# A change to a kernel

A Trainium2 kernel in raw Bass for eight cores. Each change is traced through the code before it is run; then its result is given, and at the end why.

## The inputs

From the reference program:

~~~python
D_MODEL = 1024
BATCH = 4
SEQ = 4096
DEPTH = 2
D_MIX = D_MODEL
N_MIXERS = 4
D_GROUP = D_MIX // N_MIXERS
HEADS_PER_MIXER = 4
HEAD_DIM = D_GROUP // HEADS_PER_MIXER
CHUNK = 128
CONF_KERNEL = 31
POOL_WINDOWS = (2, 4, 8, 16)
SHORT_KERNEL = 3
N_EXPERTS = 16
N_EXPERT_GROUPS = 4
EXPERTS_PER_GROUP = N_EXPERTS // N_EXPERT_GROUPS
TOP_K = 2
D_EXPERT = 512
D_IN_GMLP = 2 * D_GROUP
D_IN_CONF = 2 * D_GROUP
D_IN_POOL = D_GROUP
D_IN_SCONV = 3 * D_GROUP
D_IN = D_IN_GMLP + D_IN_CONF + D_IN_POOL + D_IN_SCONV
ALPHA = (2 * DEPTH) ** 0.25
BETA = (8 * DEPTH) ** -0.25
LN_EPS = 1e-5
RMS_EPS = 1e-6
kernel_name = "hybrid_gmlp_conformer_pool_shortconv_sharedrouter_moe"
def setup_inputs(seed: int = 0) -> dict:
    key = jax.random.key(seed)
    ks = jax.random.split(key, 24)
    L = DEPTH
    def nrm(k, shape, scale):
        return jax.random.normal(k, shape, jnp.float32) * scale
    return {
        "x": nrm(ks[0], (BATCH, SEQ, D_MODEL), 1.0),
        "w_in": nrm(ks[1], (L, D_MODEL, D_IN), D_MODEL ** -0.5),
        "gm_ln_g": 1.0 + nrm(ks[2], (L, D_GROUP), 0.02),
        "gm_ln_b": nrm(ks[3], (L, D_GROUP), 0.02),
        "gm_w_s": nrm(ks[4], (L, HEADS_PER_MIXER, CHUNK, CHUNK), CHUNK ** -0.5),
        "gm_b_s": 1.0 + nrm(ks[5], (L, HEADS_PER_MIXER, CHUNK), 0.02),
        "cf_dw_w": nrm(ks[6], (L, CONF_KERNEL, D_GROUP), CONF_KERNEL ** -0.5),
        "cf_dw_b": nrm(ks[7], (L, D_GROUP), 0.02),
        "cf_ln_g": 1.0 + nrm(ks[8], (L, D_GROUP), 0.02),
        "cf_ln_b": nrm(ks[9], (L, D_GROUP), 0.02),
        "cf_pw": nrm(ks[10], (L, D_GROUP, D_GROUP), D_GROUP ** -0.5),
        "pool_w": nrm(ks[11], (L, len(POOL_WINDOWS), HEAD_DIM, HEAD_DIM), HEAD_DIM ** -0.5),
        "pool_scale": 1.0 + nrm(ks[12], (L, D_GROUP), 0.02),
        "sc_w": nrm(ks[13], (L, SHORT_KERNEL, D_GROUP), SHORT_KERNEL ** -0.5),
        "mix_norm_g": 1.0 + nrm(ks[14], (L, D_MIX), 0.02),
        "w_o": nrm(ks[15], (L, D_MIX, D_MODEL), BETA * D_MIX ** -0.5),
        "ln1_g": 1.0 + nrm(ks[16], (L, D_MODEL), 0.02),
        "ln1_b": nrm(ks[17], (L, D_MODEL), 0.02),
        "router_w": nrm(ks[18], (D_MODEL, N_EXPERTS), D_MODEL ** -0.5),
        "router_b": nrm(ks[19], (N_EXPERTS,), 0.01),
        "exp_w_gate": nrm(ks[20], (L, N_EXPERTS, D_MODEL, D_EXPERT), D_MODEL ** -0.5),
        "exp_w_up": nrm(ks[21], (L, N_EXPERTS, D_MODEL, D_EXPERT), D_MODEL ** -0.5),
        "exp_w_down": nrm(ks[22], (L, N_EXPERTS, D_EXPERT, D_MODEL), BETA * D_EXPERT ** -0.5),
        "ln2_g": 1.0 + nrm(ks[23], (L, D_MODEL), 0.02),
        "ln2_b": nrm(jax.random.fold_in(ks[23], 1), (L, D_MODEL), 0.02),
    }
~~~

## The kernel

This version passes the check below. Parts that the changes do not touch are left out, as marked.

~~~python
from contextlib import ExitStack
import numpy as np
import concourse.bass as bass
import concourse.mybir as mybir
from concourse.bass_utils import run_bass_kernel_spmd
F32 = mybir.dt.float32
BF16 = mybir.dt.bfloat16
I32 = mybir.dt.int32
U32 = mybir.dt.uint32
ALU = mybir.AluOpType
AF = mybir.ActivationFunctionType
AX = mybir.AxisListType
_DSZ = {F32: 4, BF16: 2, I32: 4, U32: 4}
L = 2
D = 1024
NCORES = 8
SEQ = 4096
TM = 2048
HALO = 128
T = TM + HALO
NT = T // 128
NE = 16
DE = 512
NB = 512
ALPHA = float((2 * L) ** 0.25)
LN_EPS = 1e-5
RMS_EPS = 1e-6
BLOCKS = [(0, 128), (128, 512), (640, 512), (1152, 512), (1664, 384), (2048, 128)]
XW = D + 4
NQ = 24
# ... lines 31 to 33 left out
NROWS = TRASH0 + 128
NPP = 90
PP_DW = 0
PP_DWB = 62
PP_CLG = 64
PP_CLB = 66
PP_PSC = 68
PP_SCW = 70
PP_MG = 76
PP_BS = 82
PP_PG = 86
PAIRS = [(0, 1), (1, 2), (2, 3), (0, 2), (1, 3), (0, 3)]
# ... lines 46 to 48 left out
        def even(t):
            a, b, c = sorted(t)
            return b - a == c - b
        def perms(xs):
            if not xs:
                yield []
            for i in range(len(xs)):
                for rest in perms(xs[:i] + xs[i + 1:]):
                    yield [xs[i]] + rest
# ... lines 58 to 62 left out
POSA, POSB = _pair_positions()
PRE = (0, 1, 2, 5, 7, 9, 11, 13)
TICKS = 38
NPOS = 14
class Buf:
    def __init__(self, handle, dtype, whole):
        self.h = handle
        self.dtype = dtype
        self.whole = whole
        self.entries = {}
# ... lines 73 to 89 left out
    def __init__(self, pool):
        self.pool = pool
        self.seq = None
        self.first = None
        self.last = None
        self.slot = None
        self.left = 0
        self.hist = {}
    def __call__(self, f0=0, f1=None, p0=0, p1=None, fn=None, dt=None):
        pl = self.pool
        if f1 is None:
            f1 = pl.F
        if p1 is None:
            p1 = pl.P
        assert 0 <= f0 < f1 <= pl.F and 0 <= p0 < p1 <= pl.P, (pl.name, f0, f1, p0, p1)
        return Ref(self, p0, p1, f0, f1, fn)
class Ref:
    __slots__ = ("tile", "p0", "p1", "f0", "f1", "fn")
    def __init__(self, tile, p0, p1, f0, f1, fn):
        self.tile = tile
        self.p0 = p0
        self.p1 = p1
        self.f0 = f0
        self.f1 = f1
        self.fn = fn
    def v(self, fn):
        g = self.fn
        return Ref(self.tile, self.p0, self.p1, self.f0, self.f1, fn if g is None else (lambda ap: fn(g(ap))))
    @property
    def box(self):
        t = self.tile.pool
        if t.whole:
            return (0, t.P, 0, t.F * t.esz)
        return (self.p0, self.p1, self.f0 * t.esz, self.f1 * t.esz)
    @property
    def n(self):
        return self.f1 - self.f0
    @property
    def buf(self):
        return self.tile.pool.slots[self.tile.slot]
    @property
    def ap(self):
        a = self.buf.h[self.p0:self.p1, self.f0:self.f1]
        return a if self.fn is None else self.fn(a)
def _ov(a, b):
    return a[0] < b[1] and b[0] < a[1] and a[2] < b[3] and b[2] < a[3]
def _cov(o, i):
    return o[0] <= i[0] and i[1] <= o[1] and o[2] <= i[2] and i[3] <= o[3]
class Op:
    __slots__ = ("E", "fn", "w", "r", "dur", "idx", "npred", "succ", "ready", "kind", "nbytes", "newt", "tiles", "tab",
                 "end", "prio", "engs", "deps", "behind", "sk", "val", "lag")
class Eng:
    def __init__(self, name, eng):
        self.name = name
        self.e = eng
        self.ticket = 0
        self.seen = {}
LAT = 0.14
DMA_BW = {"sp": 0.26e6, "pool": 0.34e6}
DMA_LAT = 2.0
class Prog:
    def __init__(self, nc, st):
        self.nc = nc
        self.st = st
# ... lines 154 to 158 left out
        self.engs = [self.pe, self.act, self.dve, self.pool, self.sp]
        self.ops = []
        self.sems = {}
        for E in self.engs:
            self.sems[E.name] = st.enter_context(nc.semaphore("t_" + E.name))
# ... lines 164 to 166 left out
        for E, n in ((self.sp, 24), (self.pool, 24)):
            for k in range(n):
                key = "d_%s%d" % (E.name, k)
                self.sems[key] = st.enter_context(nc.semaphore(key))
# ... lines 171 to 175 left out
    def sbpool(self, name, n, F, dt=F32, P=128):
        p = Pool(name, P, F, dt)
        for k in range(n):
            h = self.st.enter_context(self.nc.sbuf_tensor("s_%s%d" % (name, k), [P, F], dt))
            p.slots.append(Buf(h, dt, False))
        p.free = [(0.0, k) for k in range(n)]
        return p
    def sb(self, name, F, dt=F32, P=128):
        return Tile(self.sbpool(name, 1, F, dt, P))
    def dram(self, name, parts):
        p = Pool(name, 1, parts, F32)
        p.slots.append(Buf(None, F32, False))
        p.free = [(0.0, 0)]
        return Tile(p)
    def add(self, E, fn, w=(), r=(), dur=0.1, kind="c", nbytes=0, tab=None, deps=()):
        o = Op()
        o.E = E
        o.fn = fn
# ... lines 194 to 256 left out
        for p, ts in pools.values():
# ... lines 258 to 268 left out
    def schedule(self):
# ... lines 270 to 280 left out
        while len(order) < n:
# ... lines 282 to 317 left out
            E = o.E
# ... lines 319 to 386 left out
    def stuck(self, ready):
        out = []
        for E in self.engs:
            for o in sorted(ready[E.name], key=lambda o: o.prio)[:2]:
                out.append((E.name, o.idx, [(t.pool.name, t.seq, t.pool.next_seq, len(t.pool.free)) for t in o.tiles
                                            if t.slot is None]))
        return out
    def region(self, fn, w, r, engs, dur=0.4, E=None):
        o = self.add(E or self.dve, fn, w, r, dur, "r")
        o.engs = engs
        return o
    def _wait(self, E, sk, val):
        if E.seen.get(sk, 0) >= val:
            return
        E.e.wait_ge(self.sems[sk], val)
        E.seen[sk] = val
    def emit(self, order):
        for o in order:
            E = o.E
# ... lines 406 to 429 left out
            if o.kind == "r":
                def wait(engs=o.engs, need=need):
                    for e in engs:
                        for sk, val in need.items():
                            if e.seen.get(sk, 0) < val:
                                e.e.wait_ge(self.sems[sk], val)
                ins = o.fn(wait)
            else:
                for sk, val in need.items():
                    self._wait(E, sk, val)
                ins = o.fn(E.e)
            if dma:
                self.dcount[key] += 16
                ins.then_inc(self.sems[key], 16)
                sk, val = key, self.dcount[key]
            else:
                E.ticket += 1
                ins.then_inc(self.sems[E.name], 1)
                sk, val = E.name, E.ticket
            o.sk, o.val = sk, val
# ... lines 450 to 461 left out
def build(n_layers=L, stop=None):
    nc = bass.Bass("TRN2", target_bir_lowering=False)
    def din(name, shape):
        return nc.dram_tensor(name, list(shape), F32, kind="ExternalInput").ap()
# ... lines 466 to 481 left out
    xs_d = nc.dram_tensor("xs_rows", [NROWS, XW], F32).ap()
    x1_d = nc.dram_tensor("x1_rows", [T, D], F32).ap()
    bw_d = nc.dram_tensor("bw", [L, NE, 3, 128, 2, 2080], BF16).ap()[..., 0:2048]
    out_d = nc.dram_tensor("out", [TM, D], F32, kind="ExternalOutput").ap()
    with ExitStack() as st:
        pg = Prog(nc, st)
        PE, ACT, DVE, POOL, SP = pg.pe, pg.act, pg.dve, pg.pool, pg.sp
        KP = pg.sbpool("k", 11, 4096, BF16)
        XP = pg.sbpool("x", 9, XW)
        FP = pg.sbpool("f", 15, 544)
        HP = pg.sbpool("h", 4, 544, BF16)
        BP = pg.sbpool("b", 2, 1024, BF16)
        TP = pg.sbpool("t", 1, 1024, BF16)
        XO = pg.sbpool("xo", 1, XW)
        GO = pg.sbpool("go", 1, 32)
        CHP = pg.sbpool("ch", 2, 64, BF16)
        GP = pg.sbpool("g", 5, 256)
        GB = pg.sbpool("gb", 2, 256, BF16)
        SMP = pg.sbpool("sm", 10, 32)
        LP = pg.sbpool("lp", 1, 2048)
        RP = pg.sbpool("r", 6, 96)
        RBP = pg.sbpool("rb", 2, 112, BF16)
        PSP = Pool("ps", 128, 512, F32, True)
        PSP.names = []
        for k in range(8):
            h = st.enter_context(nc.psum_tensor("ps%d" % k, [128, 512], F32))
            PSP.slots.append(Buf(h, F32, True))
        PSP.free = [(0.0, k) for k in range(8)]
        IXP = pg.sbpool("ix", 2, 32, U32)
        YP = pg.sbpool("y", 2, 2048, BF16)
        OUTD = pg.dram("outd", 40)
        XSD = pg.dram("xsd", 32)
        SOD = pg.dram("sod", 40)
        ZD = pg.dram("zd", 32)
        BWD = [pg.dram("bwd%d" % l, NE * 3) for l in range(L)]
        cst = pg.sb("cst", 352)
        hm = pg.sb("hm", 2)
        rbb = pg.sb("rbb", NE)
        identb = pg.sb("identb", 128, BF16)
        uppb = pg.sb("uppb", 128, BF16)
# ... lines 522 to 524 left out
        epsr = pg.sb("epsr", 1)
        rwb = pg.sb("rwb", 8 * NE, BF16)
        ppb = pg.sbpool("ppb", 2, NPP)
        bc3p = pg.sbpool("bc3", 1, 768)
        pwbp = pg.sbpool("pwb", 1, 512, BF16)
        pbdp = pg.sbpool("pbd", 1, 256, BF16)
        wmp = pg.sbpool("wm", 1, 512, BF16)
        cntp = pg.sbpool("cnt", 2, NQ)
        gcntp = pg.sbpool("gcnt", 2, 4)
        spm = pg.sb("spm", NT)
        ovi = pg.sbpool("ovi", L, 4, I32)
        nspi = pg.sbpool("nspi", L, 1, I32)
        iota17 = pg.sb("iota17", NT)
        mark = st.enter_context(nc.sbuf_tensor("s_mark", [1, 100 * L], BF16))
        marks = [0]
        rgi = pg.sb("rgi", 20, I32)
        slotf = pg.sb("slotf", NT)
        sloti = pg.sb("sloti", NT, I32)
        tokf = pg.sb("tokf", NQ)
        toki = pg.sb("toki", NQ, I32)
        valid = pg.sb("valid", NQ)
        bound = {n: nc.gpsimd.to_reg(n - 1) for n in (T, TM)}
        identf = cst(0, 128)
        maskT = cst(128, 256)
# ... lines 549 to 551 left out
        invw = lambda j, p0, p1: cst(296 + j, 297 + j, p0, p1)
        iota24 = cst(300, 300 + NQ)
        tokid = lambda i: cst(330 + i, 331 + i)
        ovb = cst(348, 352)
        def bank():
            return Tile(PSP)
        def b16(t, f0, f1):
            return t().v(lambda ap: ap.bitcast(BF16)[:, f0:f1])
        def cols(dst):
            return dst.n
        def mm(out, lhsT, rhs, start, stop, n=None, f32=False):
            n = n or rhs.n
            d = max(n, 200) / 2.2e3 * (4 if f32 else 1)
            pg.add(PE, lambda e: e.matmul(out.ap, lhsT.ap, rhs.ap, start=start, stop=stop), [out], [lhsT, rhs], d)
        def tr(out, in_):
            pg.add(PE, lambda e: e.transpose(out=out.ap, in_=in_.ap, identity=identb().ap), [out], [in_, identb()], 0.106)
        TABS = {AF.Ln: "le", AF.Exp: "le", AF.Silu: "si"}
        def act(out, in_, func, bias=None, scale=None, n=None):
            kw = {}
            if bias is not None:
                kw["bias"] = bias
            if scale is not None:
                kw["scale"] = scale
            rr = [in_] + [a for a in (bias, scale) if isinstance(a, Ref)]
            n = n or in_.n
            d = 0.2 + n * 0.00084 + 0.09 * (len(rr) - 1)
            pg.add(ACT, lambda e: e.activation(out=out.ap, in_=in_.ap, func=func,
                                               **{k: (a.ap if isinstance(a, Ref) else a) for k, a in kw.items()}),
                   [out], rr, d, tab=TABS.get(func))
        def val(s):
            return s.ap if isinstance(s, Ref) else s
        def dd(E, n, two):
            if E is POOL:
                return 0.15 + n * (0.0022 if two else 0.0013)
            return 0.13 + n * 0.0011
        def tt(E, out, a, b, op, n=None):
            pg.add(E, lambda e: e.tensor_tensor(out=out.ap, in0=a.ap, in1=b.ap, op=op), [out], [a, b],
                   dd(E, n or out.n, True))
        def ts(E, out, a, s1, op0, s2=None, op1=None, n=None):
            rr = [a] + [s for s in (s1, s2) if isinstance(s, Ref)]
            if op1 is None:
                fn = lambda e: e.tensor_scalar(out=out.ap, in0=a.ap, scalar1=val(s1), scalar2=None, op0=op0)
            else:
                fn = lambda e: e.tensor_scalar(out=out.ap, in0=a.ap, scalar1=val(s1), scalar2=val(s2), op0=op0, op1=op1)
            pg.add(E, fn, [out], rr, dd(E, n or out.n, False))
        def stt(out, a, s, b, op0, op1, n=None):
            rr = [a, b] + ([s] if isinstance(s, Ref) else [])
            pg.add(DVE, lambda e: e.scalar_tensor_tensor(out=out.ap, in0=a.ap, scalar=val(s), in1=b.ap, op0=op0, op1=op1),
                   [out], rr, dd(DVE, n or out.n, True) + 0.05)
        def cpy(E, out, in_, n=None):
            n = n or out.n
            if E is ACT:
                pg.add(E, lambda e: e.copy(out=out.ap, in_=in_.ap), [out], [in_], 0.2 + n * 0.00084)
            else:
                pg.add(E, lambda e: e.tensor_copy(out=out.ap, in_=in_.ap), [out], [in_], dd(E, n, False))
        def mset(E, out, v):
            pg.add(E, lambda e: e.memset(out.ap, v), [out], [], 0.1 + out.n * 0.001)
        def dma(E, out, in_, w, r, nbytes, deps=()):
            pg.add(E, lambda e: e.dma_start(out=val(out), in_=val(in_)), w, r, 1.0 if E is POOL else 0.08, "d", nbytes, deps=deps)
        def bns(out, in_, n=None):
            pg.add(DVE, lambda e: e.bn_stats(out=out.ap, in_=in_.ap), [out], [in_], 0.1 + (n or in_.n) * 0.00115)
        def bna(out, in_):
            pg.add(DVE, lambda e: e.bn_aggr(out=out.ap, in_=in_.ap), [out], [in_], 0.13)
        def rsum(out, in_, n):
            pg.add(DVE, lambda e: e.reduce_sum(out=out.ap, in_=in_.ap, axis=AX.X), [out], [in_], 0.07 + n * 0.00108)
        def rsq(out, in_, eps, scale=None):
            act(out, in_, AF.Ln, bias=eps, scale=scale)
            act(out, out, AF.Exp, scale=-0.5)
# ... lines 620 to 650 left out
        def newk():
            inuse[0] += 1
            return Tile(KP)
        def landed(k):
            return k is None or k in (copied[:-4] if ahead else copied)
        def drop(n, most=11):
            inuse[0] -= n
            while stream and stream[0] is not None and inuse[0] < most and landed(stream[0][0]):
                stream.pop(0)[1]()
        def halves(ap):
            return ap.rearrange("p (c n) -> p c n", c=2)
        def want_w_in(l, lw):
            lw.win = [None] * 4
            def piece(c):
                t = newk()
                dma(POOL, t().v(halves), halves(w_in_d[l, c]), [t()], [], 128 * 4096 * 4, deps=lw.odeps if c == 3 else ())
                t.load = pg.ops[-1]
                lw.win[c] = t
            for c in range(4):
                if l and c == 3:
                    stream.append(None)
                stream.append((None, lambda c=c: piece(c)))
        def want_w_o(l, lw):
            lw.wo = [None] * 2
            def piece(c):
                t = newk()
                dma(POOL, t().v(halves), halves(w_o_d[l, c]), [t()], lw.after, 128 * 4096 * 4, deps=lw.odeps)
                t.load = pg.ops[-1]
                lw.wo[c] = t
            for c in range(2):
                stream.append((None, lambda c=c: piece(c)))
        def expert_src(l, e, k):
            if k < 2:
                return halves, (wg_d, wu_d)[k][l, e].rearrange("(p c k) n -> p c (k n)", c=2, k=4)
            return halves, halves(wd_d[l, e])
        def copy_ahead(l, e, k):
            deps = pg.ops[-1:] + made[-3:-2]
            if l == 0:
                deps = deps + zeroed
            copied.append((l, e, k))
            v, src = expert_src(l, e, k)
            dma(POOL, bw_d[l, e, k], src, [BWD[l](e * 3 + k, e * 3 + k + 1)], [], 128 * 4096 * 6, deps=deps)
            made.append(pg.ops[-1])
# ... lines 694 to 696 left out
        def tick(l):
            ticks[0] += 1
            while ahead and (3 * len(PRE) - len(ahead)) * TICKS < ticks[0] * 3 * len(PRE):
                copy_ahead(l, *ahead.pop(0))
        def want_expert(l, lw, e):
            lw.ex[e] = [None] * 3
            def piece(k):
                t = newk()
                if e in PRE:
                    b_ = BWD[l](e * 3 + k, e * 3 + k + 1)
                    dma(SP, t().v(halves), bw_d[l, e, k], [t()], [b_], 128 * 4096 * 2)
                else:
                    v, src = expert_src(l, e, k)
                    dma(POOL, t().v(v), src, [t()], lw.after, 128 * 4096 * 4)
                lw.ex[e][k] = t
            for k in range(3):
                stream.append(((l, e, k) if e in PRE else None, lambda k=k: piece(k)))
        def load_params(l, lw, deps=()):
# ... lines 715 to 722 left out
            dma(SP, wst(0, 512), gmwT_d[l], [wst(0, 512)], [], 128 * 2048, deps=deps)
            dma(POOL, lw.pwb().v(lambda ap: ap.rearrange("p (k n) -> p k n", k=2)),
                cf_pw_d[l].rearrange("(k p) n -> p k n", p=128), [lw.pwb()], [], 256 * 1024, deps=deps)
            dma(POOL, lw.pbd().v(lambda ap: ap.rearrange("p (k n) -> p k n", k=2)),
                pbd_d[l].rearrange("(k p) n -> p k n", p=128), [lw.pbd()], [], 256 * 512, deps=deps)
            tt(DVE, lw.wm().v(lambda ap: ap.rearrange("p (h t) -> p h t", h=4)),
# ... lines 729 to 733 left out
        def load_lnp(l, which, after=()):
            t = Tile(LP)
            dma(SP, t(), lnp_d[l, :, which * 2048:(which + 1) * 2048], [t()], list(after), 128 * 8192)
            return t
        def load_diag(lw):
            lw.dg = [newk(), newk()]
            for j in range(2):
                for k in range(31):
                    c = PP_DW + j * 31 + k
                    o = lw.dg[j](k * 128, (k + 1) * 128)
                    if k % 2:
                        ts(POOL, o, identb(), lw.pp(c, c + 1), ALU.mult, 0.0, ALU.add)
                    else:
                        act(o, identb(), AF.Identity, scale=lw.pp(c, c + 1))
        rsem = [st.enter_context(nc.semaphore("rg%d" % k)) for k in range(17)]
        for a, c in zip(rsem, rsem[1:]):
            assert c.num == a.num + 1
        rswd = [st.enter_context(nc.semaphore("rw%d" % k)) for k in range(L)]
        osem = [[st.enter_context(nc.semaphore("og%d_%d" % (g, k))) for k in range(5)] for g in range(4 * L)]
        regs = [nc.alloc_registers("og%d" % k) for k in range(5)]
        ENGN = [E.name for E in pg.engs]
        def done(E=DVE):
            if E is SP:
                return E.e.nop()
            marks[0] += 1
            o = mark[0:1, marks[0] - 1:marks[0]]
            if E is ACT:
                return nc.scalar.copy(out=o, in_=onesb(0, 1, 0, 1).ap)
            return E.e.memset(o, 0.0)
        class Chain:
            def __init__(self, sems):
                self.sems = sems
                self.keys = [PE, ACT, DVE, "load", "store"]
                self.count = [0] * 5
                self.seen = {}
                self.hist = {}
            def wait(self, E, k):
                if k >= 0 and self.seen.get((E.name, k), 0) < self.count[k]:
                    E.e.wait_ge(self.sems[k], self.count[k])
                    self.seen[(E.name, k)] = self.count[k]
            def do(self, E, fn, w, r, d=None):
                need = {}
                for lst, wr in ((r, False), (w, True)):
                    for t in lst:
                        for (k, kw), v in self.hist.setdefault(id(t), {}).items():
                            if (wr or kw or t.pool.whole) and not (E is PE and self.keys[k] is PE):
                                need[k] = max(need.get(k, 0), v)
                for k, v in need.items():
                    if self.seen.get((E.name, k), 0) < v:
                        E.e.wait_ge(self.sems[k], v)
                        self.seen[(E.name, k)] = v
                k = self.keys.index(d or E)
                self.count[k] += 16 if d else 1
                ins = fn(E.e)
                ins.then_inc(self.sems[k], 16 if d else 1)
                for t in r:
                    self.hist[id(t)][(k, False)] = self.count[k]
                for t in w:
                    self.hist[id(t)] = {(k, True): self.count[k]}
        class Steps:
            def __init__(self):
                self.count = {}
                self.seen = {}
                self.hist = {}
                self.nd = 0
            def sem(self, k):
                if k in ENGN:
                    return rsem[ENGN.index(k)]
                return rsem[5 + k[1]]
            def wait(self, E, k, v):
                if self.seen.get((E.name, k), 0) < v:
                    E.e.wait_ge(self.sem(k), v)
                    self.seen[(E.name, k)] = v
            def do(self, E, fn, w, r, d=False):
                need = {}
                for lst, wr in ((r, False), (w, True)):
                    for t in lst:
                        t = t.tile if isinstance(t, Ref) else t
                        for (k, kw), v in self.hist.setdefault(id(t), {}).items():
                            if wr or kw or t.pool.whole:
                                need[k] = max(need.get(k, 0), v)
                for k, v in need.items():
                    if E is not PE or k != "pe":
                        self.wait(E, k, v)
                ins = fn(E.e)
                if d:
                    k = ("h", self.nd)
                    self.nd += 1
                    n = 16
                else:
                    k, n = E.name, 1
                self.count[k] = self.count.get(k, 0) + n
                ins.then_inc(self.sem(k), n)
                for t in r:
                    t = t.tile if isinstance(t, Ref) else t
                    self.hist[id(t)][(k, False)] = self.count[k]
                for t in w:
                    t = t.tile if isinstance(t, Ref) else t
                    self.hist[id(t)] = {(k, True): self.count[k]}
            def end(self, engs=None):
                engs = engs or pg.engs
                for E in engs:
                    for k, v in self.count.items():
                        self.wait(E, k, v)
                nc.multi_engine_barrier([E.e.engine for E in engs], sems_to_clear=range(rsem[0].num, rsem[-1].num + 1))
        def spill_region(l, lw, behind):
# ... lines 840 to 856 left out
            def body(wait):
                nc.regs_load(regs[4], nsp(0, 1, 0, 1).ap)
                with nc.If_cmp(regs[4], 0, "IS_GT"):
                    wait()
                    S = Steps()
                    S.do(DVE, lambda e: e.memset(off.ap, 0.0), [rt], [])
                    S.end()
                    with nc.Fori(0, T, 128) as i:
                        tile_body(i)
                    for t in range(NT):
                        store_body(t)
                return done()
            def pick(V, src, dst):
                V(lambda e: e.tensor_scalar(out=s2(8, 24).ap, in0=c16.ap, scalar1=ctr.ap, scalar2=None, op0=ALU.is_equal), [s2], [rt])
                V(lambda e: e.tensor_tensor(out=s2(8, 24).ap, in0=s2(8, 24).ap, in1=src.ap, op=ALU.mult), [s2], [s2, rt])
                V(lambda e: e.reduce_sum(out=dst.ap, in_=s2(8, 24).ap, axis=AX.X), [s2], [s2])
            def tile_body(i):
                S = Steps()
                S.do(SP, lambda e: e.dma_start(out=x().ap, in_=xs_d[bass.ds(i + SPILL0, 128), :]), [x], [], True)
                gt, t1 = rt(0, 16), rt(16, 40)
                V = lambda fn, w_, r_: S.do(DVE, fn, w_, r_)
# ... lines 878 to 902 left out
                with nc.Fori(0, NE) as ex:
# ... lines 904 to 908 left out
                    S = Steps()
                    V = lambda fn, w_, r_: S.do(DVE, fn, w_, r_)
# ... lines 911 to 914 left out
                S = Steps()
                V = lambda fn, w_, r_: S.do(DVE, fn, w_, r_)
# ... lines 917 to 928 left out
            def store_body(t):
                S = Steps()
                S.do(SP, lambda e: e.dma_start(out=x().ap, in_=xs_d[SPILL0 + t * 128:SPILL0 + (t + 1) * 128, :]), [x], [], True)
                V = lambda fn, w_, r_: S.do(DVE, fn, w_, r_)
# ... lines 933 to 937 left out
                for k, v in S.count.items():
                    S.wait(POOL, k, v)
                scatter_dma(l, x(0, D), rgi(16, 17))(POOL.e).then_inc(rswd[l], 16)
                for E in pg.engs:
                    E.e.wait_ge(rswd[l], 16 * (t + 1))
                S.end()
            def expert_body(ex, gt):
                S = Steps()
                V = lambda fn, w_, r_: S.do(DVE, fn, w_, r_)
                def load(t, src_of):
                    for c in range(2):
                        sf_ = stg[c]
                        i_ = sf_().ap.bitcast(F32)
                        src, dst = src_of(c, i_)
                        S.do(SP, lambda e, src=src, dst=dst: e.dma_start(out=dst, in_=src), [sf_], [], True)
                        o = t(c * 2048, (c + 1) * 2048)
                        if c:
                            S.do(ACT, lambda e, o=o, i_=i_: e.copy(out=o.ap, in_=i_), [t], [sf_])
                        else:
                            V(lambda e, o=o, i_=i_: e.tensor_copy(out=o.ap, in_=i_), [t], [sf_])
# ... lines 958 to 960 left out
                pick(V, gt, s2(4, 5))
                for bk, t in ((b0, ka), (b1, kb)):
                    for fc in range(4):
                        for kc in range(8):
                            S.do(PE, lambda e, bk=bk, t=t, fc=fc, kc=kc: e.matmul(
                                bk(fc * 128, fc * 128 + 128).ap, t(kc * 512 + fc * 128, kc * 512 + fc * 128 + 128).ap,
                                xt(kc * 128, kc * 128 + 128).ap, start=kc == 0, stop=kc == 7), [bk], [t, xt])
                S.do(ACT, lambda e: e.activation(out=sg(0, 512).ap, in_=b0().ap, func=AF.Silu), [sg], [b0])
                V(lambda e: e.tensor_tensor(out=hT(0, 512).ap, in0=sg(0, 512).ap, in1=b1().ap, op=ALU.mult), [hT], [sg, b1])
                load(kd, lambda c, dst: (wd_d[l][bass.ds(ex, 1), :, c * 2048:(c + 1) * 2048].rearrange("o p f -> p (o f)"), dst))
                for nh, bk in ((0, b2), (1, b3)):
                    for fc in range(4):
                        S.do(PE, lambda e, bk=bk, nh=nh, fc=fc: e.matmul(
                            bk().ap, hT(fc * 128, fc * 128 + 128).ap, kd(fc * 1024 + nh * 512, fc * 1024 + nh * 512 + 512).ap,
                            start=fc == 0, stop=fc == 3), [bk], [hT, kd])
                    V(lambda e, bk=bk, nh=nh: e.scalar_tensor_tensor(
                        out=x(nh * 512, nh * 512 + 512).ap, in0=bk().ap, scalar=s2(4, 5).ap, in1=x(nh * 512, nh * 512 + 512).ap,
                        op0=ALU.mult, op1=ALU.add), [x], [bk, s2, x])
                S.end()
            pg.region(body, w, r, pg.engs, 1.0)
            pg.ops[-1].behind = behind
        def group_overflow(l, lw, g):
            C = Chain(osem[l * 4 + g])
            xo, to, go = Tile(XO), Tile(TP), Tile(GO)
            hts = {}
            def part(fn, w, r, engs, E):
                def body(wait):
                    with nc.If_cmp(regs[g], 0, "IS_GT"):
                        wait()
                        fn()
                    return done(E)
                pg.region(body, [t if isinstance(t, Ref) else t() for t in w], r, engs, 0.25, E)
            def load():
                def fn():
                    C.do(SP, lambda e: e.dma_start(out=xo().ap, in_=xs_d[OV0 + g * 128:OV0 + (g + 1) * 128, :]), [xo], [], "load")
                part(fn, [xo], [XSD(), ZD()], [SP], SP)
                pg.ops[-1].lag = 8.0
            flat = {}
            def cast():
                xb = flat[0] = Tile(BP)
                def fn():
                    V = lambda f, w_, r_: C.do(DVE, f, w_, r_)
                    V(lambda e: e.tensor_scalar(out=xb().ap, in0=xo(0, D).ap, scalar1=1.0 / ALPHA, scalar2=None,
                                                op0=ALU.mult), [xb], [xo])
                part(fn, [xb], [xo(), XSD()], [DVE], DVE)
            def flip():
                xb, pt = flat[0], bank()
                def fn():
                    for kc in range(8):
                        C.do(PE, lambda e, kc=kc: e.transpose(
                            out=b16(pt, kc * 128, (kc + 1) * 128).ap,
                            in_=xb().ap.rearrange("p (m k) -> p k m", k=8)[:, kc, :], identity=identb().ap), [pt], [xb])
                part(fn, [pt], [xb(), identb()], [PE], DVE)
                pg.ops[-1].lag = 1.5
                def fn2():
                    C.do(DVE, lambda e: e.tensor_copy(out=to().ap, in_=b16(pt, 0, 1024).ap), [to], [pt])
                part(fn2, [to], [pt(), xb()], [DVE], DVE)
                def fn3():
                    V = lambda f, w_, r_: C.do(DVE, f, w_, r_)
                    V(lambda e: e.tensor_scalar(out=go(8, 14).ap, in0=cst(300 + 6 * g, 306 + 6 * g).ap,
                                                scalar1=xo(D + 3, D + 4).ap, scalar2=None, op0=ALU.is_equal), [go], [xo])
                    V(lambda e: e.memset(go(0, 4).ap, 0.0), [go], [])
                    for k, (a, c) in enumerate(PAIRS):
                        for ee, m in ((a, D), (c, D + 1)):
                            V(lambda e, ee=ee, m=m, k=k: e.scalar_tensor_tensor(
                                out=go(ee, ee + 1).ap, in0=go(8 + k, 9 + k).ap, scalar=xo(m, m + 1).ap,
                                in1=go(ee, ee + 1).ap, op0=ALU.mult, op1=ALU.add), [go], [xo, go])
                part(fn3, [go], [xo(), cst()], [DVE], DVE)
            def up(e4, w):
                wg, wu, _ = w
                b0, b1, sg = bank(), bank(), Tile(FP)
                hT = hts[e4] = Tile(HP)
                def fn():
                    for bk, t in ((b0, wg), (b1, wu)):
                        for fc in range(4):
                            for kc in range(8):
                                C.do(PE, lambda e, bk=bk, t=t, fc=fc, kc=kc: e.matmul(
                                    bk(fc * 128, fc * 128 + 128).ap, t(kc * 512 + fc * 128, kc * 512 + fc * 128 + 128).ap,
                                    to(kc * 128, kc * 128 + 128).ap, start=kc == 0, stop=kc == 7), [bk], [to])
                part(fn, [b0, b1], [wg(), wu(), to()], [PE], DVE)
                pg.ops[-1].lag = 4.0
                def fn2():
                    C.do(ACT, lambda e: e.activation(out=sg(0, 512).ap, in_=b0().ap, func=AF.Silu), [sg], [b0])
                    C.do(DVE, lambda e: e.tensor_tensor(out=hT(0, 512).ap, in0=sg(0, 512).ap, in1=b1().ap, op=ALU.mult),
                         [hT], [sg, b1])
                part(fn2, [sg, hT], [b0(), b1(), wg(), wu(), to()], [ACT, DVE], DVE)
            def down(e4, w):
                wd = w[2]
                hT = hts[e4]
                b0, b1 = bank(), bank()
                def fn():
                    for nh, bk in ((0, b0), (1, b1)):
                        for fc in range(4):
                            C.do(PE, lambda e, bk=bk, nh=nh, fc=fc: e.matmul(
                                bk().ap, hT(fc * 128, fc * 128 + 128).ap,
                                wd(fc * 1024 + nh * 512, fc * 1024 + nh * 512 + 512).ap,
                                start=fc == 0, stop=fc == 3), [bk], [hT])
                part(fn, [b0, b1], [wd(), hT()], [PE], DVE)
                pg.ops[-1].lag = 2.0
                def fn2():
                    for nh, bk in ((0, b0), (1, b1)):
                        C.do(DVE, lambda e, bk=bk, nh=nh: e.scalar_tensor_tensor(
                            out=xo(nh * 512, nh * 512 + 512).ap, in0=bk().ap, scalar=go(e4, e4 + 1).ap,
                            in1=xo(nh * 512, nh * 512 + 512).ap, op0=ALU.mult, op1=ALU.add), [xo], [bk, go, xo])
                part(fn2, [xo], [b0(), b1(), wd(), hT(), go()], [DVE], DVE)
            def store():
                def fn():
                    V = lambda f, w_, r_: C.do(DVE, f, w_, r_)
                    for c in range(2):
                        V(lambda e, c=c: e.bn_stats(out=go(8 + c * 6, 14 + c * 6).ap, in_=xo(c * 512, (c + 1) * 512).ap), [go], [xo])
                    V(lambda e: e.bn_aggr(out=go(20, 22).ap, in_=go(8, 20).ap), [go], [go])
                    V(lambda e: e.tensor_tensor(out=go(24, 25).ap, in0=lw.gcn(g, g + 1).ap, in1=iota_p.ap, op=ALU.is_gt), [go], [])
                    V(lambda e: e.scalar_tensor_tensor(out=go(25, 26).ap, in0=xo(D + 2, D + 3).ap, scalar=-60000.0,
                                                       in1=go(24, 25).ap, op0=ALU.add, op1=ALU.mult), [go], [xo, go])
                    V(lambda e: e.tensor_scalar(out=go(25, 26).ap, in0=go(25, 26).ap,
                                                scalar1=60000.0 + (0 if l == L - 1 else HALO), scalar2=None, op0=ALU.add), [go], [go])
                    V(lambda e: e.tensor_copy(out=go(26, 27).ap.bitcast(I32), in_=go(25, 26).ap), [go], [go])
                part(fn, [go], [xo(), cst(), lw.gcn()], [DVE], DVE)
                def fn1():
                    C.do(ACT, lambda e: e.activation(out=go(23, 24).ap, in_=go(21, 22).ap, func=AF.Ln, bias=epsl().ap), [go], [go])
                    C.do(ACT, lambda e: e.activation(out=go(23, 24).ap, in_=go(23, 24).ap, func=AF.Exp, scale=-0.5), [go], [go])
                part(fn1, [go(23, 24)], [go(8, 22), epsl()], [ACT], DVE)
                pg.ops[-1].lag = 4.0 if g < 3 else 0.5
                def fn2():
                    V = lambda f, w_, r_: C.do(DVE, f, w_, r_)
                    V(lambda e: e.scalar_tensor_tensor(out=xo(0, D).ap, in0=xo(0, D).ap, scalar=go(20, 21).ap,
                                                       in1=lw.ln2(0, D).ap, op0=ALU.subtract, op1=ALU.mult), [xo], [xo, go])
                    V(lambda e: e.scalar_tensor_tensor(out=xo(0, D).ap, in0=xo(0, D).ap, scalar=go(23, 24).ap,
                                                       in1=lw.ln2(D, 2 * D).ap, op0=ALU.mult, op1=ALU.add), [xo], [xo, go])
                part(fn2, [xo], [go(), lw.ln2()], [DVE], DVE)
                pg.ops[-1].lag = 3.0 if g < 3 else 0.0
                def fn3():
                    C.do(POOL, scatter_dma(l, xo(0, D), go(26, 27).v(lambda ap: ap.bitcast(I32))), [], [xo, go], "store")
                    C.wait(POOL, 4)
                part(fn3, [xo, go, (OUTD if l == L - 1 else SOD)(24 + g, 25 + g)], [ZD()], [POOL], POOL)
            return load, cast, flip, up, down, store
        def load_counts(l, lw):
            gi = lw.gi
            engs = pg.engs
            def body(wait):
                wait()
                for g in range(4):
                    nc.regs_load(regs[g], gi(g, g + 1, 0, 1).ap)
                return done()
            scat = [o for o in pg.ops if o.kind == "d" and o.E is POOL][-1]
            pg.region(body, [], [gi()], engs)
            pg.ops[-1].deps.append(scat)
        def load_x(l, i, deps):
            x = Tile(XP)
            if l == 0:
                dma(SP, x(0, D), x_d[i * 128:(i + 1) * 128, :], [x(0, D)], [], 128 * 4096, deps=deps)
            else:
                dma(SP, x(0, D), x1_d[i * 128:(i + 1) * 128, :], [x(0, D)], [SOD(), ZD()], 128 * 4096)
            return x
        def make_xT(l, b, xs):
            t0, nb = BLOCKS[b]
            xT = newk()
            for r, x in enumerate(xs):
                xb = Tile(BP)
                cpy(ACT, xb(), x(0, D))
                pt = bank()
                for kc in range(8):
                    tr(b16(pt, kc * 128, (kc + 1) * 128), xb().v(lambda ap, kc=kc: ap.rearrange("p (m k) -> p k m", k=8)[:, kc, :]))
                dst = xT(0, 8 * nb).v(lambda ap, r=r: ap.rearrange("p (k t) -> p k t", k=8)[:, :, r * 128:(r + 1) * 128])
                cpy(ACT, dst, b16(pt, 0, 1024).v(lambda ap: ap.rearrange("p (k t) -> p k t", k=8)), n=1024)
            return xT
        def win(lw, kc, c0, c1):
            t = lw.win[c0 // 512]
            c = c0 % 512
            return t(kc * 512 + c, kc * 512 + c + (c1 - c0))
        def zmm(lw, bk, xT, nb, col0):
            for kc in range(8):
                mm(bk(0, nb), win(lw, kc, col0, col0 + 128), xT(kc * nb, (kc + 1) * nb), kc == 0, kc == 7)
        def G_tile(lw, xT, nb, r, y):
            c0 = r * 128
# ... lines 1136 to 1168 left out
        def rms_group(lw, yf, nb, gcol, y, c0, sqscale=None):
            p = bank()
            for j in range(2):
                sq = Tile(FP)
                act(sq(0, nb), yf[j], AF.Square, scale=sqscale[j] if sqscale else None)
                mm(p(0, nb), ones(), sq(0, nb), j == 0, j == 1, f32=True)
            ve = Tile(FP)
            rsq(ve(0, nb), p(0, nb), epsr(), scale=1.0 / 256.0)
            for j in range(2):
                stt(y((c0 + j) * nb, (c0 + j + 1) * nb), yf[j], lw.pp(gcol + j, gcol + j + 1), ve(0, nb), ALU.mult, ALU.mult)
# ... lines 1179 to 1242 left out
        def P_section(lw, xT, nb, st_, y, first, state_only):
# ... lines 1244 to 1260 left out
            for j in range(2):
                z = zs[j]
                X = Tile(FP)
                Y = Tile(FP)
# ... lines 1265 to 1314 left out
        def ln_row(x, s, p):
            h = x(0, D)
            stt(h, h, s(12, 13), p(0, D), ALU.subtract, ALU.mult)
            stt(h, h, s(15, 16), p(D, 2 * D), ALU.mult, ALU.add)
        def ln_stats(x, s):
            for c in range(2):
                bns(s(c * 6, c * 6 + 6), x(c * 512, (c + 1) * 512))
            bna(s(12, 14), s(0, 12))
        def O_tile(lw, nb, r, ys, x):
            c0 = r * 128
            for nh in range(2):
                p = bank()
                for n, kc in enumerate((0, 1, 4, 5, 6, 7, 2, 3)):
                    y = ys[kc // 4]
                    k = kc % 4
                    mm(p(), y(k * nb + c0, k * nb + c0 + 128),
                       lw.wo[kc // 4]((kc % 4) * 1024 + nh * 512, (kc % 4) * 1024 + (nh + 1) * 512), n == 0, n == 7)
                h = x(nh * 512, (nh + 1) * 512)
                stt(h, h, ALPHA, p(), ALU.mult, ALU.add)
# ... lines 1334 to 1460 left out
        def load_pair(q):
            x = Tile(XP)
            dma(SP, x(), xs_d[q * 128:(q + 1) * 128, :], [x()], [XSD(), ZD()], 128 * XW * 4)
            return x
        def scatter_dma(l, x, ii):
            d_, n = (out_d, TM) if l == L - 1 else (x1_d, T)
            return lambda e: e.indirect_dma_start(
                out=d_[:, :], out_offset=bass.IndirectOffsetOnAxis(ap=ii.ap, axis=0), in_=x.ap, in_offset=None,
                bounds_check=bound[n], oob_is_err=False)
        def scatter_out(l, x, ii, w):
            pg.add(POOL, scatter_dma(l, x, ii), [w], [x, ii, ZD()], 1.2, "d", 128 * 4096)
        def moe_layer(l, lw, nx, more):
            last = l == L - 1
            xst = [newk() for _ in range(4)]
            def prep(g, ks, tiles):
                pos = POSA if g % 2 == 0 else POSB
                for k in ks:
# ... lines 1478 to 1486 left out
                    tiles[k] = x
            def expert(g, e4, tiles, w, between, inside, then):
                pos = POSA if g % 2 == 0 else POSB
                mine = sorted((pos[k], k) for k, pr in enumerate(PAIRS) if e4 in pr)
# ... lines 1491 to 1494 left out
                def down(n, k, at, pitch):
                    x = tiles[k]
                    gc = D + (0 if PAIRS[k][0] == e4 else 1)
                    for nh in range(2):
                        py = bank()
                        for fc in range(4):
                            mm(py(), hT(at + fc * pitch, at + fc * pitch + 128),
                               wd(fc * 1024 + nh * 512, fc * 1024 + nh * 512 + 512), fc == 0, fc == 3)
                        h = x(nh * 512, (nh + 1) * 512)
                        stt(h, py(), x(gc, gc + 1), h, ALU.mult, ALU.add)
# ... lines 1505 to 1611 left out
        def mixer_layer(l, lw):
# ... lines 1613 to 1622 left out
            for b, (t0, nb) in enumerate(BLOCKS):
# ... lines 1624 to 1675 left out
                if so:
                    continue
                lg = Tile(RP)
                for r in range(nt):
                    O_tile(lw, nb, r, ys, xs[r])
                    if b:
                        tick(l)
                if end:
                    drop(2, 7)
                for r in range(nt):
                    A_tile(lw, xs[r], lg, r)
                cnt, gcn = router(l, b, lg, xs, cnt, gcn)
            assert not ahead
            ts(DVE, valid(), cnt(), iota_p, ALU.is_gt)
            lw.gcn = gcn
            lw.gi = Tile(ovi)
            cpy(DVE, lw.gi(), gcn())
            s = Tile(SMP)
            rsum(s(0, 1), spm(), NT)
            p = bank()
            mm(p(0, 1), ones(), s(0, 1), True, True, f32=True)
            lw.nsp = Tile(nspi)
            cpy(DVE, lw.nsp(), p(0, 1))
        def YV(t, off):
            return lambda a, c: t(off + a, off + c)
        dma(POOL, rwb(), rw_d.rearrange("(p k) n -> p (k n)", k=8), [rwb()], [], 128 * 512)
        lws = [W() for _ in range(L)]
        for l, lw in enumerate(lws):
            lw.after = []
            lw.odeps = []
            lw.ex = [None] * NE
            want_w_in(l, lw)
            if l == 0:
                stream.append(None)
            want_w_o(l, lw)
            stream.append(None)
            for e in range(NE):
                want_expert(l, lw, e)
        for l, lw in enumerate(lws):
            nx = lws[l + 1] if l + 1 < L else None
            mixer_layer(l, lw)
            def more(l=l, nx=nx):
                if nx is not None:
                    load_params(l + 1, nx, pg.ops[-1:])
# ... lines 1720 to 1728 left out
_CACHE = {}
# ... lines 1730 to 1819 left out
~~~

## The check

Each version is built for the chip and then run in the instruction-level simulator with its race detector on. The run must end, and the outputs must be finite and agree with the reference within bounds. A version can fail by a data race, a semaphore race, a deadlock, NaN or inf, wrong values, a read of memory that it has not written, or a refusal by the build. The simulator fills memory that was never written with NaN and refuses most reads of bytes that still belong to an earlier tile.

## Change 1, to the kernel above

~~~diff
--- before.py
+++ after.py
@@ -532,11 +532,11 @@
         cntp = pg.sbpool("cnt", 2, NQ)
         gcntp = pg.sbpool("gcnt", 2, 4)
         spm = pg.sb("spm", NT)
-        ovi = pg.sbpool("ovi", L, 4, I32)
+        ovi = pg.sbpool("ovi", L, 4 + NE, I32)
         nspi = pg.sbpool("nspi", L, 1, I32)
         iota17 = pg.sb("iota17", NT)
-        mark = st.enter_context(nc.sbuf_tensor("s_mark", [1, 100 * L], BF16))
-        marks = [0]
+        mark = st.enter_context(nc.sbuf_tensor("s_mark", [1, 80], BF16))
+        marks = [0, 0]
         rgi = pg.sb("rgi", 20, I32)
         slotf = pg.sb("slotf", NT)
         sloti = pg.sb("sloti", NT, I32)
@@ -750,13 +750,16 @@
             assert c.num == a.num + 1
         rswd = [st.enter_context(nc.semaphore("rw%d" % k)) for k in range(L)]
         osem = [[st.enter_context(nc.semaphore("og%d_%d" % (g, k))) for k in range(5)] for g in range(4 * L)]
+        esem = [st.enter_context(nc.semaphore("oe%d" % k)) for k in range(NE * L)]
         regs = [nc.alloc_registers("og%d" % k) for k in range(5)]
+        eregs = [nc.alloc_registers("oe%d" % k, engines=[E.e.engine for E in (PE, ACT, DVE)]) for k in range(NE)]
         ENGN = [E.name for E in pg.engs]
         def done(E=DVE):
             if E is SP:
                 return E.e.nop()
-            marks[0] += 1
-            o = mark[0:1, marks[0] - 1:marks[0]]
+            marks[E is POOL] += 1
+            k = 64 + marks[E is POOL] % 16 if E is POOL else marks[E is POOL] % 64
+            o = mark[0:1, k:k + 1]
             if E is ACT:
                 return nc.scalar.copy(out=o, in_=onesb(0, 1, 0, 1).ap)
             return E.e.memset(o, 0.0)
@@ -983,9 +986,9 @@
             C = Chain(osem[l * 4 + g])
             xo, to, go = Tile(XO), Tile(TP), Tile(GO)
             hts = {}
-            def part(fn, w, r, engs, E):
+            def part(fn, w, r, engs, E, reg=regs[g]):
                 def body(wait):
-                    with nc.If_cmp(regs[g], 0, "IS_GT"):
+                    with nc.If_cmp(reg, 0, "IS_GT"):
                         wait()
                         fn()
                     return done(E)
@@ -1030,39 +1033,45 @@
                 wg, wu, _ = w
                 b0, b1, sg = bank(), bank(), Tile(FP)
                 hT = hts[e4] = Tile(HP)
+                sem, reg = esem[l * NE + g * 4 + e4], eregs[g * 4 + e4]
                 def fn():
                     for bk, t in ((b0, wg), (b1, wu)):
                         for fc in range(4):
                             for kc in range(8):
-                                C.do(PE, lambda e, bk=bk, t=t, fc=fc, kc=kc: e.matmul(
+                                ins = nc.tensor.matmul(
                                     bk(fc * 128, fc * 128 + 128).ap, t(kc * 512 + fc * 128, kc * 512 + fc * 128 + 128).ap,
-                                    to(kc * 128, kc * 128 + 128).ap, start=kc == 0, stop=kc == 7), [bk], [to])
-                part(fn, [b0, b1], [wg(), wu(), to()], [PE], DVE)
+                                    to(kc * 128, kc * 128 + 128).ap, start=kc == 0, stop=kc == 7)
+                    ins.then_inc(sem, 1)
+                part(fn, [b0, b1], [wg(), wu(), to()], [PE], DVE, reg)
                 pg.ops[-1].lag = 4.0
                 def fn2():
-                    C.do(ACT, lambda e: e.activation(out=sg(0, 512).ap, in_=b0().ap, func=AF.Silu), [sg], [b0])
-                    C.do(DVE, lambda e: e.tensor_tensor(out=hT(0, 512).ap, in0=sg(0, 512).ap, in1=b1().ap, op=ALU.mult),
-                         [hT], [sg, b1])
-                part(fn2, [sg, hT], [b0(), b1(), wg(), wu(), to()], [ACT, DVE], DVE)
+                    nc.scalar.wait_ge(sem, 1)
+                    nc.scalar.activation(out=sg(0, 512).ap, in_=b0().ap, func=AF.Silu).then_inc(sem, 1)
+                    nc.vector.wait_ge(sem, 2)
+                    nc.vector.tensor_tensor(out=hT(0, 512).ap, in0=sg(0, 512).ap, in1=b1().ap, op=ALU.mult).then_inc(sem, 1)
+                part(fn2, [sg, hT], [b0(), b1(), wg(), wu(), to()], [ACT, DVE], DVE, reg)
             def down(e4, w):
                 wd = w[2]
                 hT = hts[e4]
                 b0, b1 = bank(), bank()
+                sem, reg = esem[l * NE + g * 4 + e4], eregs[g * 4 + e4]
                 def fn():
+                    nc.tensor.wait_ge(sem, 3)
                     for nh, bk in ((0, b0), (1, b1)):
                         for fc in range(4):
-                            C.do(PE, lambda e, bk=bk, nh=nh, fc=fc: e.matmul(
-                                bk().ap, hT(fc * 128, fc * 128 + 128).ap,
-                                wd(fc * 1024 + nh * 512, fc * 1024 + nh * 512 + 512).ap,
-                                start=fc == 0, stop=fc == 3), [bk], [hT])
-                part(fn, [b0, b1], [wd(), hT()], [PE], DVE)
+                            ins = nc.tensor.matmul(bk().ap, hT(fc * 128, fc * 128 + 128).ap,
+                                                   wd(fc * 1024 + nh * 512, fc * 1024 + nh * 512 + 512).ap,
+                                                   start=fc == 0, stop=fc == 3)
+                    ins.then_inc(sem, 1)
+                part(fn, [b0, b1], [wd(), hT()], [PE], DVE, reg)
                 pg.ops[-1].lag = 2.0
                 def fn2():
+                    nc.vector.wait_ge(sem, 4)
                     for nh, bk in ((0, b0), (1, b1)):
-                        C.do(DVE, lambda e, bk=bk, nh=nh: e.scalar_tensor_tensor(
+                        nc.vector.scalar_tensor_tensor(
                             out=xo(nh * 512, nh * 512 + 512).ap, in0=bk().ap, scalar=go(e4, e4 + 1).ap,
-                            in1=xo(nh * 512, nh * 512 + 512).ap, op0=ALU.mult, op1=ALU.add), [xo], [bk, go, xo])
-                part(fn2, [xo], [b0(), b1(), wd(), hT(), go()], [DVE], DVE)
+                            in1=xo(nh * 512, nh * 512 + 512).ap, op0=ALU.mult, op1=ALU.add)
+                part(fn2, [xo], [b0(), b1(), wd(), hT(), go()], [DVE], DVE, reg)
             def store():
                 def fn():
                     V = lambda f, w_, r_: C.do(DVE, f, w_, r_)
@@ -1101,6 +1110,8 @@
                 wait()
                 for g in range(4):
                     nc.regs_load(regs[g], gi(g, g + 1, 0, 1).ap)
+                for k in range(NE):
+                    nc.regs_load(eregs[k], gi(4 + k, 5 + k, 0, 1).ap)
                 return done()
             scat = [o for o in pg.ops if o.kind == "d" and o.E is POOL][-1]
             pg.region(body, [], [gi()], engs)
@@ -1689,7 +1700,16 @@
             ts(DVE, valid(), cnt(), iota_p, ALU.is_gt)
             lw.gcn = gcn
             lw.gi = Tile(ovi)
-            cpy(DVE, lw.gi(), gcn())
+            cpy(DVE, lw.gi(0, 4), gcn())
+            ov, oe = Tile(RP), Tile(RP)
+            ts(DVE, ov(0, NQ), cnt(), 128.0, ALU.subtract, 0.0, ALU.max)
+            by = lambda rf, f, k: rf.v(lambda ap: ap.rearrange("p (g f) -> p g f", f=f)[:, :, k])
+            for e4 in range(4):
+                a, c, d = [k for k, pr in enumerate(PAIRS) if e4 in pr]
+                o = by(oe(0, NE), 4, e4)
+                tt(DVE, o, by(ov(0, NQ), 6, a), by(ov(0, NQ), 6, c), ALU.add, n=4)
+                tt(DVE, o, o, by(ov(0, NQ), 6, d), ALU.add, n=4)
+            cpy(DVE, lw.gi(4, 4 + NE), oe(0, NE))
             s = Tile(SMP)
             rsum(s(0, 1), spm(), NT)
             p = bank()
~~~

### Trace

**Step 1. The hunks in order.**
- `ovi` widens from 4 to `4 + NE` = 20 int32 columns, two slots. `s_mark` shrinks from 200 to 80 bf16 columns, and `marks` has two counters.
- `esem` adds 32 semaphores. `eregs` adds 16 register sets on PE, ACT and DVE. `done` now cycles columns 0..63, or 64..79 for POOL.
- `part` takes a `reg`, by default `regs[g]`.
- `up` and `down` use `esem[l * NE + g * 4 + e4]` and `eregs[g * 4 + e4]` instead of chain `C`. They touch `b0`, `b1`, `sg`, `hT`, `to`, `go` and `xo`.
- `load_counts` loads columns 4..19 of `gi`.
- `mixer_layer` takes two `RP` tiles and fills `gi(4, 20)`.

**Step 2. Space and marks.** `ovi` adds 2 x 64 = 128 bytes per partition, while `s_mark` goes from 400 to 160 bytes, so the payload falls by 112 bytes. Semaphores visible: 5 + 48 + 17 + 2 + 40 = 112, plus 32 = 144. The Trainium skill gives 256 in its overview. It does not state a register limit; 5 + 16 = 21 named registers on three engines stays an open build risk.

Can a mark column be written twice without order? Per layer the DVE parts are cast 4, flip 12, up 32, down 32 and store 12, which is 92, plus the counts and spill regions: 94, or 188 in all. The first mark goes to column 1, the 63rd to 63, the 64th to 0 and the 65th to column 1 again. All writers of column 1 are DVE memsets on one queue. POOL makes four marks per layer, columns 65 to 72, with no repeat. SP returns a `nop`. No printed caller passes ACT. Nothing reads `mark`, and between two DVE writes of one column, 64 marks apart, DVE waits on its own later tickets.

**Step 3. Who writes the new counts?** `ov(0, 24)` is `max(cnt - 128, 0)`. For `e4 = 0` the pairs holding 0 are k = 0, 3, 5; for 1 they are 0, 1, 4; for 2 they are 1, 2, 3; for 3 they are 2, 4, 5. Each list has three entries, so the unpacking holds.

`by(oe, 4, e4)` names columns e4, 4+e4, 8+e4, 12+e4, and the four trips fill all 16. `by(ov, 6, k)` names k, 6+k, 12+k, 18+k. Shapes are [128, 4] on every operand, in fp32 SBUF on DVE. The `g*6 + k` layout matches `cst(300 + 6 * g, 306 + 6 * g)` being compared with `xo(D + 3)`. The lambdas bind `f` and `k` as parameters of `by`, so no late binding occurs. The final copy writes `gi(4, 20)` and the first copy `gi(0, 4)`; the region reads all of `gi()`, which overlaps both boxes.

**Step 4. Can an expert be skipped that has rows?** A row in the overflow tile has a pair index, and `valid` is `cnt > iota_p`, so a pair holds 128 rows. A pair with an overflow row has cnt at least 129, hence `ov` at least 1, and both its experts get at least 1. Conversely a positive `oe` should mean a positive group count; the router that forms `gcn` is left out. For a skipped expert, every row within the group count has `go(e4)` equal to 0, so skipping changes nothing in those rows.

**Step 5. The new semaphore, by value.** The last of 64 matmuls raises it to 1. ACT: `nc.scalar.wait_ge(sem, 1)`, Silu, 2. DVE: `wait_ge(sem, 2)`, multiply, 3. PE: `wait_ge(sem, 3)`, 8 matmuls, 4. DVE: `wait_ge(sem, 4)`. Each value has one possible incrementer, and index `l * NE + g * 4 + e4` runs 0..31 without repetition. The same register guards all four parts, so no engine waits for a skipped one. One increment on the last matmul suffices: the TensorE page says matmuls complete in program order. DVE reads `b1` only after ACT has finished `b0`.

**Step 6. The waits that left with `C`.**
- `to` before `up`: the writer is flip's `tensor_copy` on DVE, followed by the `done` memset carrying the ticket. `part(..., [wg(), wu(), to()], [PE], ...)` makes PE wait for it through `wait()`. The memset follows the copy in a strict FIFO.
- `xo` landing from DMA: SP's `nop` says nothing about completion. DVE itself passed the load wait in `cast`, where `C.do(DVE, ..., [xb], [xo])` needs 16. That wait stands before any down on DVE, given a positive group count.
- `go` before down: `fn3` writes it on DVE, and the down part reads `go()`, so the DVE ticket is needed.
- `xo` from one expert to the next: first down writes, `done` follows, and the next part names `xo` again. The VectorE page warns that same-engine read-after-write needs a semaphore or an intervening op. The memset is such an op, and the ticket wait adds to it. How `emit` forms `need` is left out, but the region loop makes every listed engine wait for it.
- `store` after down: `C.hist` no longer knows the accumulations, but its first part reads `xo()` and is behind the last down's ticket and memset.

**Step 7. Reuse of what PE reads.** The PE parts return a DVE mark that does not prove PE finished. Is a bank or weight freed by it? `fn2` of `up` again names `b0(), b1(), wg(), wu(), to()`, and its DVE mark follows `wait_ge(sem, 2)`. `fn2` of `down` names `b0(), b1(), wd(), hT()` behind value 4. When not taken, neither PE nor DVE touches them.

Could a skipped part's mark hide an older reader on another engine? Its `wait()` sits inside the `If`, exactly where it did for a group with no overflow; the bookkeeping that answers this is in `add` and `emit`, left out. Within one group, `to` and `xo` cross mixed taken and skipped experts: each taken PE reader of `to` was already awaited by DVE, whose later marks stay in order.

**Step 8. Registers across layers.** Layer 1 reloads `eregs` in `load_counts`. Layer 1's rows come through `load_x`, which reads `SOD()`, written by layer 0's store parts; those follow the downs. `load_counts` therefore cannot precede an old use. The loads sit after `wait()`, behind both copies into `gi`. `up` and `down` emit only on PE, ACT and DVE, the three engines that own `eregs`; their marks are DVE.

**Step 9. Weighing.** No fault was followed to an end. The riskiest new access is the DVE accumulation into `xo` without a chain wait; it is closed by `part(fn2, [xo], [b0(), b1(), wd(), hT(), go()], [DVE], DVE, reg)` and the mark between successive downs. What remains is builder behaviour: register supply and a branch on three engines. The forecast is a pass.

Verdict before the run: it passes the check (chance of passing: 77 in 100).

### Result

The version passed the check. It also gave the right result on a Trainium2 chip.

## Why change 1 passed

A near version failed with a data race:

~~~text
RaceCondition: Single-core race (core 0)
WRITE(s_mark) without proper synchronization with prior op WRITE(s_mark) which is Pool instruction #158, but this WRITE is only synchronized with Pool instructions through #149.
Prior Instruction I-7244 :  PL Memset out=[dt.bfloat16@s_mark_set+25:[[64, 1], [1, 1]]] mode=Const constant=0  update:S[t_pool]++1
Current Instruction I-11579 : DVE Memset out=[dt.bfloat16@s_mark_set+25:[[64, 1], [1, 1]]] mode=Const constant=0  update:S[t_dve]++1
~~~

From that version to this one:

~~~diff
--- before.py
+++ after.py
@@ -536,6 +536,6 @@
         nspi = pg.sbpool("nspi", L, 1, I32)
         iota17 = pg.sb("iota17", NT)
-        mark = st.enter_context(nc.sbuf_tensor("s_mark", [1, 64], BF16))
-        marks = [0]
+        mark = st.enter_context(nc.sbuf_tensor("s_mark", [1, 80], BF16))
+        marks = [0, 0]
         rgi = pg.sb("rgi", 20, I32)
         slotf = pg.sb("slotf", NT)
@@ -758,6 +758,6 @@
             if E is SP:
                 return E.e.nop()
-            marks[0] += 1
-            k = marks[0] % 64
+            marks[E is POOL] += 1
+            k = 64 + marks[E is POOL] % 16 if E is POOL else marks[E is POOL] % 64
             o = mark[0:1, k:k + 1]
             if E is ACT:
~~~

The riskiest change is reusing mark columns. In the kernel before it, `marks[0] += 1` gave each mark its own column out of `100 * L` = 200. The printed callers make 94 DVE and 4 POOL marks per layer, 196 in all, so none repeated.

With reuse, the second writer of a column must be ordered after the first. The near version used one counter, `k = marks[0] % 64`, for both engines. Its message names a Pool memset and a DVE memset on `s_mark_set+25`, with the DVE one synchronized only through Pool #149 while the earlier write is #158. The rule comes from the message: two writes of the same bytes by two engines need a wait between them. No `Ref` names `mark`, so the tracker makes no such wait.

Here `k = 64 + marks[E is POOL] % 16 if E is POOL else marks[E is POOL] % 64` keeps DVE in columns 0 to 63 and POOL in 64 to 79. POOL's 8 marks take 65 to 72 without repeating. DVE's 188 do repeat, on one queue, 64 marks apart, with DVE's waits on its own tickets in between.

The expert skip holds as well: one register guards all four parts of an expert, and `sem` climbs 1, 2, 3, 4 with one incrementer for each value.

The trace in hindsight. Step 2 decided the case: it gave DVE columns 0..63 and POOL 65 to 72, and found the repeated columns to have DVE writers only. The recounts hold: 92 DVE parts and 94 DVE marks per layer, 188 in all, 144 visible semaphores, and 112 bytes saved. Step 2 did not say that a shared counter would have raced; the near run shows it. Steps 2 and 9 left register supply and a branch on three engines open; the pass settles both for this build. Steps 4, 6 and 7 rested partly on left-out lines of `router`, `add` and `emit`; the pass agrees with them for these inputs. Whether the test input took an overflow branch is not printed.

To carry over. When scratch columns outside the dependency tracker begin to be reused, list the engine that writes each column and check that no two engines share one without a wait between their writes, and that one engine's repeated writes have its own wait or an explicit drain between them, even if nothing reads the value.
